# A change to a kernel

A Trainium2 kernel in Tile for eight cores. Each change is traced through the code before it is run; then its result is given, and at the end why.

## The inputs

From the reference program:

~~~python
D_MODEL = 1024
BATCH = 1
SEQ = 1024
DEPTH = 2
RMS_EPS = 1e-5
CONV_WIDTH = 4
MLSTM_HEADS = 4
MLSTM_DH = D_MODEL // (2 * MLSTM_HEADS)
MLSTM_W = MLSTM_HEADS * MLSTM_DH
MLSTM_CHUNK = 64
DIFF_HEADS = 4
DIFF_DH = D_MODEL // (4 * DIFF_HEADS)
DIFF_DV = 2 * DIFF_DH
DIFF_QK_W = DIFF_HEADS * DIFF_DH
DIFF_W = DIFF_HEADS * DIFF_DV
Q_BLOCK = 128
AB_SPLITS = (2 * MLSTM_W, MLSTM_W, MLSTM_W, MLSTM_HEADS, MLSTM_HEADS,
             2 * DIFF_QK_W, 2 * DIFF_QK_W, DIFF_W)
AB_IN = sum(AB_SPLITS)
AB_OUT_IN = MLSTM_W + DIFF_W
SSM_INNER = 2 * D_MODEL
SSM_HEADDIM = 64
SSM_HEADS = SSM_INNER // SSM_HEADDIM
SSM_STATE = 128
SSM_GROUPS = 8
SSM_HPG = SSM_HEADS // SSM_GROUPS
SSM_CONV_CH = SSM_INNER + 2 * SSM_GROUPS * SSM_STATE
SSM_IN = SSM_INNER + SSM_CONV_CH + SSM_HEADS
SSM_CHUNK = 64
D_FF = 4 * D_MODEL
kernel_name = "hybrid_mlstm_diffattn_mamba2"
~~~

The reference program's inputs, by name, type and shape, before any split over the cores:

~~~text
x: bfloat16 [1, 1024, 1024]
norm_mix_g: bfloat16 [2, 1024]
norm_mlp_g: bfloat16 [2, 1024]
ab_w_in: bfloat16 [1, 1024, 3592]
ab_conv_w: bfloat16 [1, 4, 1024]
ab_conv_b: bfloat16 [1, 1024]
ab_i_bias: bfloat16 [1, 4]
ab_f_bias: bfloat16 [1, 4]
ab_mnorm_g: bfloat16 [1, 512]
ab_lam_q1: bfloat16 [1, 64]
ab_lam_k1: bfloat16 [1, 64]
ab_lam_q2: bfloat16 [1, 64]
ab_lam_k2: bfloat16 [1, 64]
ab_dnorm_g: bfloat16 [1, 512]
ab_w_out: bfloat16 [1, 1024, 1024]
ssm_w_in: bfloat16 [1, 1024, 6176]
ssm_conv_w: bfloat16 [1, 4, 4096]
ssm_conv_b: bfloat16 [1, 4096]
ssm_dt_bias: bfloat16 [1, 32]
ssm_a_log: bfloat16 [1, 32]
ssm_d: bfloat16 [1, 32]
ssm_norm_g: bfloat16 [1, 2048]
ssm_w_out: bfloat16 [1, 2048, 1024]
mlp_w1: bfloat16 [2, 1024, 4096]
mlp_w2: bfloat16 [2, 4096, 1024]
final_g: bfloat16 [1024]
~~~

## The kernel

This version passes the check below. Parts that the changes do not touch are left out, as marked.

~~~python
import math
import ml_dtypes
import numpy as np
from concourse import bass, mybir
P = 128
BF = mybir.dt.bfloat16
F32 = mybir.dt.float32
A = mybir.ActivationFunctionType
O = mybir.AluOpType
AX = mybir.AxisListType
D = 1024
HT = 512
EPS = 1e-5
# ... lines 14 to 17 left out
LN_SET = "natural_log_exp_and_others"
# ... lines 19 to 36 left out
R_MQ, R_MK, R_MBQ, R_MBK, R_MG, R_DG = 0, 4, 8, 9, 10, 11
# ... lines 38 to 40 left out
class Net:
# ... lines 42 to 54 left out
    def after(self, inst, prev, sync=False):
# ... lines 56 to 62 left out
    def log1p_exp(self, out, x):
        nc = self.nc
        nc.scalar.preload_act_table_set(LN_SET)
        nc.scalar.activation(out, x, A.Exp)
        nc.scalar.activation(out, out, A.Ln, bias=self.one)
    def load_inputs(self):
# ... lines 69 to 76 left out
        nc.scalar.preload_act_table_set(LN_SET)
# ... lines 78 to 99 left out
        src = ins["ab_w_in"][0].rearrange("(k p) c -> p k c", p=P)
        base = pid * P + (pid // 4) * 1544
        nc.sync.dma_start(out=wab[:, :, 512:520], in_=src[:, :, 2048:2056])
        nc.sync.dma_start(out=wab[:, :, 384:512], in_=src[:, :, bass.ds(h4 * P + 1536, P)])
        for j in (2, 0, 1):
            nc.sync.dma_start(out=wab[:, :, P * j:P * j + P], in_=src[:, :, bass.ds(base + 512 * j, P)])
# ... lines 106 to 114 left out
        s.dma_start(out=early[R_MG:R_MG + 1, :], in_=ins["ab_mnorm_g"][0:1, hs])
# ... lines 116 to 132 left out
    def late_loads(self):
# ... lines 134 to 136 left out
        def row(r, src, n=1):
            self.after(s.dma_start(out=late[r - L0:r - L0 + n, :], in_=src), g)
# ... lines 139 to 166 left out
    def load_w1(self, l):
        self.w1[l] = self.cst.tile([P, 8, 512], BF, name="w1", tag="w1")
        src = self.ins["mlp_w1"][l].rearrange("(k p) c -> p k c", p=P)
        for j in range(4):
            self.chain(self.nc.sync.dma_start(out=self.w1[l][:, 2 * j:2 * j + 2, :], in_=src[:, 2 * j:2 * j + 2, :]))
    def load_spill(self):
        nc, w2, src = self.nc, self.w2[1], self.ins["mlp_w2"][1]
# ... lines 174 to 179 left out
        for k, t in enumerate(spots, 16):
            rows = src[P * k:P * k + P, :]
# ... lines 182 to 189 left out
    def load_ring(self, src, n, first=0):
        out = []
        for k in range(first, first + n):
            t = self.wpool.tile([P, D], BF, name="wr", tag="wr")
            self.chain(self.nc.sync.dma_start(out=t[:], in_=src[P * k:P * k + P, :]))
            out.append(t)
        return out
    def prep(self):
        nc, cst, wk = self.nc, self.cst, self.wk
        self.epsc = cst.tile([P, 4], F32, name="epsc")
        nc.vector.memset(self.epsc[:, 0:1], EPS)
# ... lines 201 to 209 left out
        for _ in range(3):
# ... lines 211 to 216 left out
        st = cst.tile([P, 5, 2], F32, name="st0")
        jk = wk.tile([P, D], BF, name="jkx", tag="dT", bufs=2)
        pts = {}
        def stat(i):
            nc.scalar.activation(jk[:], xs[i][:], A.Square, accum_out=st[:, i, 0:1])
            nc.scalar.activation(st[:, i, 1:2], st[:, i, 0:1], A.Ln, scale=1.0 / D, bias=self.eps)
            nc.scalar.activation(st[:, i, 1:2], st[:, i, 1:2], A.Exp, scale=-0.5)
        def scale(i):
# ... lines 225 to 229 left out
        def evac(i):
            p3 = pts[i][:].rearrange("p (k t) -> p k t", k=8)
            if i < 4:
# ... lines 233 to 236 left out
                for k in range(n, 8):
                    nc.scalar.activation(h0a[:, k, P * i:P * i + P], p3[:, k, :], A.Copy, scale=gcol[:, k:k + 1])
# ... lines 239 to 242 left out
        scale(0)
# ... lines 244 to 248 left out
        scale(1)
# ... lines 250 to 252 left out
        scale(2)
# ... lines 254 to 256 left out
        scale(4)
# ... lines 258 to 260 left out
        scale(3)
# ... lines 262 to 284 left out
    def own_rows(self):
        nc = self.nc
        px = self.pj(BF, D)
        for k in range(8):
            nc.tensor.transpose(px[:, P * k:P * k + P], self.xo[:, P * k:P * k + P], self.ident)
        p3 = px[:].rearrange("p (k t) -> p k t", k=8)
        for h in range(2):
            nc.scalar.copy(self.xres[h][:], p3[:, :, 64 * h:64 * h + 64])
# ... lines 293 to 298 left out
    def col(self, r):
        return self.ecols[:, r:r + 1] if r < L0 else self.lcols[:, r - L0:r - L0 + 1]
    def scale_w1(self, l, ks, eng):
        for k in ks:
            eng.tensor_scalar(
                self.w1[l][:, k, :], self.w1[l][:, k, :],
                self.col((R_GM0, R_GM1)[l] + k), None, op0=O.mult)
# ... lines 306 to 308 left out
    def send_ag(self, src, dst):
        s = self.next_sem()
        inc = self.cc.remote_dma_broadcast_einops(dst[:], src[:], remote_sem=s, repeat="R p k t -> S p k R t")
        self.cc.wait_inc(s, inc, acquire=[dst[:]])
        return dst
    def send_a2a(self, src, dst):
        s = self.next_sem()
        inc = self.cc.remote_dma_broadcast_einops(dst, src, remote_sem=s, rearrange="R p S f -> S p R f")
# ... lines 317 to 333 left out
        nc.vector.memset(self.raw[1][:, 0:3], 0.0)
        nc.vector.memset(self.vext[:, :, 128:129], 1.0)
        nc.vector.memset(self.pre[:, 0:1], 0.0)
    def mlstm_setup2(self):
        nc, pool = self.nc, self.mx
        h4 = self.pid % 4
        self.gb = pool.tile([P, 2], F32, name="gb")
        nc.vector.tensor_copy(self.gb[:, 0:1], self.small[:, bass.ds(h4, 1)])
        nc.vector.tensor_copy(self.gb[:, 1:2], self.small[:, bass.ds(h4 + 4, 1)])
        self.mdiag = pool.tile([P, 10, P], BF, name="mdiag")
        for j in range(10):
            nc.vector.tensor_scalar(self.mdiag[:, j, :], self.ident, self.col(R_MQ + j), None, op0=O.mult)
    def m_values(self, hf, st, b):
        nc, wk = self.nc, self.wk
        ev = self.h0[hf]
        nb = 4 * hf
        if b == 0:
            st["og", hf] = wk.tile([P, 4, P], F32, name="og", tag="th", bufs=2)
        pv = self.pn() if hf == 0 and b == 3 else self.pj()
        for k in range(8):
            self.mm(pv[:, 0:258], ev[:, k, 2 * b:2 * b + 2, :].rearrange("p r t -> p (r t)"),
                    self.wab[:, k, 256:514], k == 0, k == 7)
        nc.vector.tensor_copy(st["G"][:, :, nb + b:nb + b + 1], pv[:, 256:258].unsqueeze(2))
        nc.vector.tensor_copy(self.vext[:, nb + b, 0:128], pv[:, 0:128])
        nc.scalar.copy(st["og", hf][:, b, :], pv[:, 128:256])
    def s8(self, st, name):
        st[name] = self.wk.tile([P, 8], F32, name=name, tag=f"{name}8")
        return st[name]
    def m_gate1(self, st):
        nc = self.nc
        G = st["G"]
        f1 = self.s8(st, "f1")
        nc.vector.tensor_scalar(f1[:], G[:, 1, :], self.gb[:, 1:2], None, op0=O.add)
        na = self.s8(st, "na")
        nc.vector.scalar_tensor_tensor(na[:], f1[:], -1.0, f1[:], op0=O.mult, op1=O.min)
        nc.scalar.activation(na[:], na[:], A.Exp)
        nc.scalar.activation(na[:], na[:], A.Ln, bias=self.one)
        lf = self.s8(st, "lf")
        nc.vector.scalar_tensor_tensor(lf[:], f1[:], 0.0, na[:], op0=O.min, op1=O.subtract)
        nc.vector.tensor_tensor_scan(self.pre[:, 1:9], lf[:], self.zero.broadcast_to([P, 8]),
                                     self.pre[:, 0:1], op0=O.add, op1=O.add)
    def m_gate2(self, st):
        nc, wk = self.nc, self.wk
        pF = self.ps()
        self.mm(pF[:, 0:8], self.f_upper[:], st["lf"][:], True, False)
        self.mm(pF[:, 0:8], self.f_ones[:], self.pre[:, 0:8], False, True)
        F = self.s8(st, "F")
        nc.vector.tensor_copy(F[:], pF[:, 0:8])
        nc.vector.scalar_tensor_tensor(self.u[:], st["G"][:, 0, :], self.gb[:, 0:1], F[:], op0=O.add, op1=O.subtract)
        for hf in range(2):
            st["du", hf] = du = wk.tile([P, 4, P], F32, name="du", tag="du", bufs=2)
            for b in range(4):
                c = 4 * hf + b
                nc.vector.tensor_scalar(du[:, b, :], self.f_ident[:], self.u[:, c:c + 1], None, op0=O.mult)
        nc.vector.tensor_scalar(self.ub[:], self.u[:], LN_SCALE, None, op0=O.add)
    def m_gate3(self, hf, st):
        nc = self.nc
        pU = self.ps()
        self.mm(pU[:], self.f_ones[:], st["du", hf][:].rearrange("p b t -> p (b t)"), True, True)
        init = 0.0 if hf == 0 else self.Mb[0][:, 511:512]
        nc.vector.tensor_tensor_scan(self.Mb[hf][:], pU[:], self.zero.broadcast_to([P, HT]), init,
                                     op0=O.max, op1=O.max)
    def m_diag(self, hf, st):
        nc, wk = self.nc, self.wk
        u = self.u[:, 4 * hf:4 * hf + 4]
        dd = wk.tile([P, 4, P], F32, name="dd", tag="du", bufs=2)
        Mb3 = self.Mb[hf][:].rearrange("p (b t) -> p b t", b=4)
        nc.vector.tensor_tensor(dd[:], Mb3, u.unsqueeze(2).broadcast_to([P, 4, P]), op=O.subtract)
        nc.vector.tensor_scalar(dd[:], dd[:], 0.0, None, op0=O.max)
        st["ed", hf] = ed = wk.tile([P, 4, P], BF, name="ed", tag=f"ed{hf}")
        nc.scalar.activation(ed[:], dd[:], A.Exp, scale=-1.0, bias=self.lnsc)
    def m_mask(self, hf, st):
        ed = st["ed", hf]
        self.nc.gpsimd.tensor_tensor(ed[:], ed[:], self.upper.unsqueeze(1).broadcast_to([P, 4, P]), op=O.mult)
    def m_last(self, hf, st):
        nc = self.nc
        if "md" not in st:
            self.s8(st, "md")
        md = st["md"]
        for b in range(4):
# ... lines 414 to 425 stand in the diff
        st["go", hf] = go = self.wk.tile([P, 4, P], BF, name="go", tag=f"go{hf}")
        nc.scalar.activation(og[:], og[:], A.Tanh, scale=0.5)
        nc.gpsimd.tensor_scalar(go[:], og[:], 0.5, 0.5, op0=O.mult, op1=O.add)
    def m_proj(self, hf, qi):
        t0 = HT * hf
        ps = self.project(self.h0[hf], self.wab, P * qi)
        self.nc.scalar.copy(self.raw[qi][:, 3 + t0:3 + t0 + HT], ps[:])
    def m_conv(self, hf, qi):
        nc = self.nc
        t0 = HT * hf
        pc = self.pj()
        for j in range(4):
            self.mm(pc[:], self.mdiag[:, 4 * qi + j, :], self.raw[qi][:, t0 + j:t0 + j + HT], j == 0, False)
        self.mm(pc[:], self.mdiag[:, 8 + qi, :], self.one_row[:], False, True)
        th = self.wk.tile([P, HT], F32, name="th", tag="th", bufs=2)
        nc.scalar.activation(th[:], pc[:], A.Tanh, scale=0.5)
        nc.vector.scalar_tensor_tensor(self.qk[qi][:, t0:t0 + HT], th[:], 1.0, pc[:], op0=O.add, op1=O.mult)
    def m_exp(self, hf, st, js):
        nc, wk = self.nc, self.wk
        for j in js:
            e0 = max(j - 4 * hf + 1, 0) * P
            if e0 == HT:
                continue
            E = self.evB[1 - hf][:, j].rearrange("p r t -> p (r t)")
            nc.scalar.activation(E[:, e0:HT], self.Mb[hf][:, e0:HT], A.Exp, scale=-1.0, bias=self.ub[:, j:j + 1])
            st["E", hf, j] = E
    def m_score(self, hf, st, j):
        nc, wk = self.nc, self.wk
        t0 = HT * hf
        jb = j - 4 * hf
        c0 = max(jb, 0) * P
        e0 = max(jb + 1, 0) * P
        pS = self.ps()
        self.mm(pS[:, c0:HT], self.qk[1][:, P * j:P * j + P], self.qk[0][:, t0 + c0:t0 + HT], True, True)
        if j % 2 == 0:
            st["ptp"] = wk.tile([P, 2, HT], BF, name="ptp", tag=f"pb{j // 2 % 2}", bufs=2)
        pt = st["ptp"][:, j % 2, :]
        if e0 < HT:
            nc.vector.tensor_tensor(pt[:, e0:HT], pS[:, e0:HT], st["E", hf, j][:, e0:HT], op=O.mult)
        if jb >= 0:
            nc.vector.tensor_tensor(pt[:, c0:e0], pS[:, c0:e0], st["ed", hf][:, jb, :], op=O.mult)
        st.setdefault(("PT", hf), []).append(pt)
    def m_pv(self, hf, st):
        nc, wk = self.nc, self.wk
        nb = 4 * hf
        st["pN", hf] = pN = [self.pn(), self.pn()]
        ss = wk.tile([P, 4], F32, name="ss", tag=f"ss{hf}")
        junk = wk.tile([P, P], BF, name="jk", tag="jk")
        st["m", hf] = m = wk.tile([P, 4], F32, name="m", tag=f"m{hf}")
        for i in range(2):
            for b in (2 * i, 2 * i + 1):
                dst = pN[i][:, 129 * (b % 2):129 * (b % 2) + 129]
                for j in range(nb + b + 1):
                    self.mm(dst, st["PT", hf][j][:, P * b:P * b + P], self.vext[:, j, :], j == 0, j == nb + b)
            den = pN[i][:, 0:258].rearrange("p (b c) -> p b c", c=129)[:, :, 128]
            for c in (2 * i, 2 * i + 1):
                nc.scalar.activation(junk[:], pN[i][:, 129 * (c % 2):129 * (c % 2) + 128], A.Square,
                                     accum_out=ss[:, c:c + 1])
            mi = m[:, 2 * i:2 * i + 2]
            nc.scalar.activation(mi, den, A.Square)
# ... lines 486 to 512 stand in the diff
            self.m_values(0, st, b)
        self.early_cols()
        self.mlstm_setup2()
        for b in range(4):
            self.m_values(1, st, b)
# ... lines 518 to 523 stand in the diff
        self.m_sig(1, st)
        self.m_conv(0, 0)
        self.m_gate3(0, st)
        self.m_conv(0, 1)
        self.m_diag(0, st)
        self.m_exp(0, st, range(4))
        self.m_mask(0, st)
# ... lines 531 to 560 stand in the diff
        for _ in mo:
            pass
    def diff_lam(self):
        nc, pool = self.nc, self.mx
        pr = pool.tile([P, 2, 64], F32, name="lampr")
        nc.vector.tensor_tensor(pr[:, 0, :], self.lam4[:, 0, :], self.lam4[:, 1, :], op=O.mult)
        nc.vector.tensor_tensor(pr[:, 1, :], self.lam4[:, 2, :], self.lam4[:, 3, :], op=O.mult)
        s2 = pool.tile([P, 2], F32, name="lams2")
        nc.vector.tensor_reduce(s2[:], pr[:], axis=AX.X, op=O.add)
        nc.scalar.activation(s2[:], s2[:], A.Exp)
        self.nlam = pool.tile([P, 1], F32, name="nlam")
        nc.vector.tensor_tensor(self.nlam[:], s2[:, 1:2], s2[:, 0:1], op=O.subtract)
        nc.vector.tensor_scalar(self.nlam[:], self.nlam[:], -LAM_INIT, None, op0=O.add)
    def d_proj(self, hf, qi):
        nc = self.nc
        t0 = HT * hf
        dst = (self.QA, self.KA)[qi]
        ps = self.project(self.h0[hf], self.wab, P * qi)
        k = -0.125 if qi == 0 else 1.0
        nc.scalar.activation(dst[0][0:64, t0:t0 + HT], ps[0:64, :], A.Copy, scale=k)
        nc.vector.tensor_scalar(dst[1][0:64, t0:t0 + HT], ps[64:128, :], k, None, op0=O.mult)
    def d_values(self, hf):
        ev = self.h0[hf]
        nb = 4 * hf
        for i in range(2):
            pv = self.pj()
            for b in range(2):
                t = 2 * i + b
                for k in range(8):
                    self.mm(pv[:, P * b:P * b + P], ev[:, k, 2 * t:2 * t + 2, :].rearrange("p r t -> p (r t)"),
                            self.wab[:, k, 256:384], k == 0, k == 7)
            self.nc.scalar.copy(self.vext[:, nb + 2 * i:nb + 2 * i + 2, 0:128],
                                pv[:, 0:256].rearrange("p (b e) -> p b e", b=2))
            yield
    def d_mm(self, st, g, m):
        nc, wk = self.nc, self.wk
        ps = self.psum.tile([P, D], F32, name="sc", tag="sc", bufs=2)
        nm = wk.tile([P, 2], F32, name="nm", tag="nm", bufs=4)
        o = 0
        for i, blk in enumerate(g):
            nk = (blk + 1) * P
            for c in range(0, nk, HT):
                n = min(HT, nk - c)
                last = c + n == nk
                self.mm(ps[:, o + c:o + c + n], self.QA[m][0:66, P * blk:P * blk + P],
                        self.KA[m][0:66, c:c + n], True, not last)
                if last:
                    self.mm(ps[:, o + nk - P:o + nk], self.ident, self.future, False, True)
            nc.vector.tensor_reduce(nm[:, i:i + 1], ps[:, o:o + nk], axis=AX.X, op=O.min)
            o += nk
        st["sc", g, m] = ps, nm
    def d_exp(self, st, g, m):
        nc, wk = self.nc, self.wk
        ps, nm = st["sc", g, m]
        pb = wk.tile([P, D], BF, name=f"pb{m}", tag=f"pb{m}", bufs=2)
        l1 = wk.tile([P, 2], F32, name="l", tag="l", bufs=4) if m else None
        o = 0
        for i, blk in enumerate(g):
            nk = (blk + 1) * P
            l = l1[:, i:i + 1] if m else st["l0"][:, blk:blk + 1]
            nc.scalar.activation(pb[:, o:o + nk], ps[:, o:o + nk], A.Exp, scale=-1.0, bias=nm[:, i:i + 1],
                                 accum_out=l)
            o += nk
        st["P", g, m] = pb
        st["l1", g] = l1
    def d_coef(self, st, g):
        nc, wk = self.nc, self.wk
        n = len(g)
        b0 = min(g)
        rl = wk.tile([P, 2], F32, name="rl", tag="rl", bufs=2)
        nc.vector.reciprocal(rl[:, 0:n], st["l1", g][:, 0:n])
        cc = wk.tile([P, 2], F32, name="cc", tag="cc", bufs=2)
        nc.vector.tensor_scalar(cc[:, 0:n], st["l0"][:, b0:b0 + n], self.nlam[:], None, op0=O.mult)
        for i, blk in enumerate(g):
            st["dg", blk] = dg = wk.tile([P, P], BF, name="dg", tag="dg", bufs=2)
            nc.vector.tensor_scalar(dg[:], self.ident, cc[:, blk - b0:blk - b0 + 1], rl[:, i:i + 1],
                                    op0=O.mult, op1=O.mult)
    def d_turn_mm(self, st, g):
        P0, P1 = st["P", g, 0], st["P", g, 1]
        tiles = []
        o = 0
        for blk in g:
            tiles += [(blk, o + P * j) for j in range(blk + 1)]
            o += (blk + 1) * P
        pds = []
        for c in range(0, len(tiles), 4):
            pd = self.pj()
            for i, (blk, a) in enumerate(tiles[c:c + 4]):
                sl = slice(a, a + P)
                self.mm(pd[:, P * i:P * i + P], P0[:, sl], self.ident, True, False)
                self.mm(pd[:, P * i:P * i + P], P1[:, sl], st["dg", blk][:], False, True)
            pds.append((pd, P * c, P * len(tiles[c:c + 4])))
        st["pd", g] = pds
    def d_turn_copy(self, st, g):
        nc, wk = self.nc, self.wk
        dT = wk.tile([P, D], BF, name="dT", tag="dT", bufs=2)
        for gi, (pd, c, n) in enumerate(st["pd", g]):
            if gi == 0:
                nc.scalar.copy(dT[:, c:c + n], pd[:, 0:n])
            else:
                nc.vector.tensor_copy(dT[:, c:c + n], pd[:, 0:n])
        st["dT", g] = dT
    def d_pv(self, st, g):
        nc = self.nc
        pN = self.pj()
        o = 0
        for i, blk in enumerate(g):
            for j in range(blk + 1):
                self.mm(pN[:, P * i:P * i + P], st["dT", g][:, o:o + P], self.vext[:, j, 0:128], j == 0, j == blk)
                o += P
        for i, blk in enumerate(g):
            junk = self.wk.tile([P, P], BF, name="jk", tag="jk")
            nc.scalar.activation(junk[:], pN[:, P * i:P * i + P], A.Square, accum_out=st["ss"][:, blk:blk + 1])
            if len(g) == 1:
                st["hr", blk] = hr = st["hrt", blk // 4][:, blk % 4, :]
# ... lines 676 to 687 stand in the diff
    def d_hm(self, st, hm, blks):
        for blk in blks:
            self.nc.vector.tensor_scalar(hm[:, blk % 4, :], st["hr", blk], st["q"][:, blk:blk + 1], 1.0 - LAM_INIT,
                                         op0=O.mult, op1=O.mult)
    def d_send(self, hf, hm):
        nc = self.nc
        pT = self.pj(BF, D)
        for b in range(4):
            nc.tensor.transpose(pT[:, P * b:P * b + P], hm[:, b, :], self.ident)
        nc.scalar.activation(self.mo[hf], pT[:, 0:HT], A.Copy, scale=self.col(R_DG))
    def diff_arm(self):
        wk = self.wk
        st = {}
        st["l0"] = wk.tile([P, 8], F32, name="l0a", tag="l0a")
        st["ss"] = wk.tile([P, 8], F32, name="dss", tag="dss")
        for h in range(2):
            st["hrt", h] = wk.tile([P, 4, P], F32, name="hr", tag="du", bufs=2)
# ... lines 705 to 720 stand in the diff
        self.diff_lam()
        for i in range(n):
# ... lines 723 to 729 stand in the diff
            self.d_exp(st, gs[i], 1)
            if i > 0:
                self.d_turn_copy(st, gs[i - 1])
            if i + 1 < n:
# ... lines 734 to 744 stand in the diff
        self.d_send(1, hm)
        hm = wk.tile([P, 4, P], BF, name="hm", tag="hm")
        self.d_hm(st, hm, (2, 3, 0, 1))
        self.d_send(0, hm)
    def send_mo(self, hf):
        self.send_a2a(self.mo[hf].rearrange("p (s f) -> p s f", s=8), self.mrecv[hf][:])
    def mixer0(self):
        tc = self.tc
        nc = self.nc
        mx = self.mx
        self.vext = mx.tile([P, 8, 129], BF, name="vext")
        self.pre = mx.tile([P, 9], F32, name="pre")
        self.u = mx.tile([P, 8], F32, name="u")
        self.ub = mx.tile([P, 8], F32, name="ub")
        self.Mb = [mx.tile([P, HT], F32, name=f"Mb{j}") for j in range(2)]
        with tc.If(self.pid < 4) as c:
            with self.banked("pm", 3, 3, 2) as self.psum:
                self.mlstm_arm()
        with c.Else():
            with self.banked("pd", 0, 4, 0) as self.psum:
                self.diff_arm()
        self.send_mo(0)
        self.send_mo(1)
    def out_proj0(self, hf):
        mr = self.mrecv[hf]
        return self.out_proj(hf, self.w_out0, lambda k: mr[:, k, :], 8, self.xres[hf], 0)
    def out_proj(self, hf, w, rhs_k, nk, xin, l):
        return self.out_proj_evac(self.out_proj_mm(w, rhs_k, nk), hf, xin, l)
    def out_proj_mm(self, w, rhs_k, nk, ds=range(8), ps=None):
        ps = ps or self.ps()
        for d in ds:
            for k in range(nk):
                self.mm(ps[:, 64 * d:64 * d + 64], w[k][:, P * d:P * d + P], rhs_k(k), k == 0, k == nk - 1)
        return ps
    def out_proj_send(self, ps, hf, xin, l):
        nc, act = self.nc, self.act
        p3 = ps[:].rearrange("p (d t) -> p d t", d=8)
        xb = act.tile([P, 8, 64], BF, name=f"xb{l}_{hf}", tag=f"xb{hf}")
        nc.vector.tensor_tensor(xb[:], p3, xin[:], op=O.add)
        self.send_ag(xb, self.ev1[l][hf])
    def out_proj_keep(self, ps, hf, xin, l):
        x1 = self.act.tile([P, 8, 64], F32, name=f"x1{l}_{hf}", tag=f"x1{hf}")
        self.nc.vector.tensor_tensor(x1[:], ps[:].rearrange("p (d t) -> p d t", d=8), xin[:], op=O.add)
        return x1
    def out_proj_evac(self, ps, hf, xin, l):
        self.out_proj_send(ps, hf, xin, l)
        return self.out_proj_keep(ps, hf, xin, l)
    def square(self, x):
        sq = self.act.tile([P, 8, 64], BF, name="sqx", tag="sqx", bufs=2)
        self.nc.scalar.activation(sq[:], x[:], A.Square)
        return sq
    def sumsq(self, sq):
        ps = self.ps()
        for d in range(8):
            self.mm(ps[:, 0:64], self.ones, sq[:, d, :], d == 0, d == 7)
        return ps
    def mlp_s1(self, l, hf):
        nc, act = self.nc, self.act
        ev = self.ev1[l][hf]
        hid = act.tile([P, 8, 4, 64], BF, name="hid", tag=f"hid{hf}")
        for f in range(4):
            ps = self.pj()
            for k in range(8):
                self.mm(ps[:], self.w1[l][:, k, P * f:P * f + P], self.rhs(ev, k), k == 0, k == 7)
            r = act.tile([P, HT], BF, name="rl", tag="rl", bufs=2)
            nc.scalar.activation(r[:], ps[:], A.Relu)
            r3 = r[:].rearrange("p (s t) -> p s t", s=8)
            nc.vector.tensor_tensor(hid[:, :, f, :], r3, r3, op=O.mult)
            if f < 3:
                yield
        self.send_a2a(hid[:].rearrange("p s f t -> p s (f t)"), self.hrecv[l][hf][:])
    def mlp_rr(self, sq):
        nc = self.nc
        pss = self.sumsq(sq)
        rr = self.act.tile([P, 64], F32, name="rr", tag="rr", bufs=2)
        nc.vector.tensor_scalar(rr[:], pss[:, 0:64], 1.0 / D, EPS, op0=O.mult, op1=O.add)
        nc.vector.reciprocal(rr[:], rr[:])
        return rr
    def mlp_s2(self, l, hf, x1, rr, out):
        nc, act = self.nc, self.act
# ... lines 825 to 835 left out
        x2 = act.tile([P, 8, 64], F32, name=f"x2{l}_{hf}", tag=f"x2{hf}")
        nc.vector.tensor_tensor(x2[:], p3, rr[:].unsqueeze(1).broadcast_to([P, 8, 64]), op=O.mult)
        nc.vector.tensor_tensor(x2[:], x2[:], x1[:], op=O.add)
        out.append(x2)
    def rstd(self, sq):
# ... lines 841 to 843 left out
        nc.scalar.activation(rs[:], pss[:, 0:64], A.Ln, scale=1.0 / D, bias=self.eps)
        nc.scalar.activation(rs[:], rs[:], A.Exp, scale=-0.5)
# ... lines 846 to 852 left out
    def ssm_load(self):
        nc, ins, cst, pid = self.nc, self.ins, self.cst, self.pid
        w = self.sp.tile([P, 8, 772], BF, name="wss", tag="wss")
        src = ins["ssm_w_in"][0].rearrange("(k p) c -> p k c", p=P)
        self.chain(nc.sync.dma_start(out=w[:, :, 0:256], in_=src[:, :, bass.ds(pid * 256, 256)]))
        self.chain(nc.sync.dma_start(out=w[:, :, 256:260], in_=src[:, :, bass.ds(pid * 4 + 6144, 4)]))
        self.chain(nc.sync.dma_start(out=w[:, :, 260:516], in_=src[:, :, bass.ds(pid * 256 + 2048, 256)]))
        self.chain(nc.sync.dma_start(out=w[:, :, 516:644], in_=src[:, :, bass.ds(pid * 128 + 4096, 128)]))
        self.chain(nc.sync.dma_start(out=w[:, :, 644:772], in_=src[:, :, bass.ds(pid * 128 + 5120, 128)]))
        self.wss = w
    def ssm_scale(self):
        for k in range(8):
            self.nc.vector.tensor_scalar(self.wss[:, k, :], self.wss[:, k, :], self.col(R_GX1 + k), None, op0=O.mult)
    def ssm_setup(self):
        nc, sp = self.nc, self.sp
        self.sdiag = sp.tile([P, 20, P], BF, name="sdiag")
        for j in range(20):
            nc.vector.tensor_scalar(self.sdiag[:, j, :], self.ident, self.col(R_ST + j), None, op0=O.mult)
        sm = self.small
        self.Aneg = sp.tile([P, 4], F32, name="Aneg")
        nc.scalar.activation(self.Aneg[:], sm[:, 12:16], A.Exp)
# ... lines 874 to 887 left out
    def ssm_begin(self, sts):
# ... lines 889 to 893 left out
        for hf, st in enumerate(sts):
            c = slice(4 * hf, 4 * hf + 4)
# ... lines 896 to 900 left out
    def ssm_z(self, hf, st):
        nc = self.nc
        ev = self.ev2[hf]
        for c in range(4):
# ... lines 905 to 909 left out
            nc.vector.tensor_tensor(self.dt[:, 4 * hf + c, :], pz[:, 256:260], self.small[:, 8:12], op=O.add)
            yield
    def ssm_dt(self, hf):
        nc = self.nc
        c = slice(4 * hf, 4 * hf + 4)
        dt, na, dA, dh, dl = (t[:, c, :] for t in (self.dt, self.na, self.dA, self.dh, self.dl))
        nc.vector.scalar_tensor_tensor(na, dt, -1.0, dt, op0=O.mult, op1=O.min)
        if hf == 1:
            nc.scalar.preload_act_table_set(LN_SET)
        nc.scalar.activation(na, na, A.Exp)
        nc.scalar.activation(na, na, A.Ln, bias=self.one)
        nc.scalar.preload_act_table_set(EXP_SET)
        nc.vector.scalar_tensor_tensor(dt, dt, 0.0, na, op0=O.max, op1=O.add)
# ... lines 923 to 926 left out
    def ssm_ex(self, hf):
# ... lines 928 to 931 left out
        self.nc.scalar.activation(self.ex[:, :, 4 * hf:4 * hf + 4, :].rearrange("p a c h -> p a (c h)"),
                                  pe[:, 0:48].rearrange("p (a n) -> p a n", a=3), A.Exp)
    def keep_warm(self, n):
        pw = self.pj()
        for _ in range(n):
# ... lines 937 to 942 left out
    def silu(self, dst, src):
# ... lines 944 to 948 left out
        self.nc.scalar.activation(th[:], src, A.Tanh, scale=0.5)
        self.nc.vector.scalar_tensor_tensor(dst, th[:], 1.0, src, op0=O.add, op1=O.mult)
# ... lines 951 to 965 left out
    def ssm_seg(self, c, st):
# ... lines 967 to 971 left out
        self.nc.scalar.activation(dec[:].rearrange("p h t -> p (h t)"), pseg[:], A.Exp)
    def ssm_chunks(self, hf, st):
        nc, sk = self.nc, self.sk
        xc, zs, ex, dth, ss = (st[n] for n in ("xc", "zs", "ex", "dth", "ss"))
        cs = [slice(P * c, P * c + P) for c in range(4)]
# ... lines 977 to 995 left out
        nc.scalar.activation(BT[:], pxb[:, 0:HT], A.Copy, scale=0.25)
# ... lines 997 to 1015 left out
        for c in range(4):
            Sb.append(self.Sb)
            if not (hf == 1 and c == 3):
                src = pl[c // 2][:, 256 * (c % 2):256 * (c % 2) + 256].rearrange("p (h e) -> p h e", h=4)
                old, new = self.S
                for h in range(4):
                    nc.vector.scalar_tensor_tensor(new[:, h, :], old[:, h, :], ex[2][:, c, h:h + 1], src[:, h, :],
                                                   op0=O.mult, op1=O.add)
# ... lines 1024 to 1031 left out
        py = []
# ... lines 1033 to 1045 left out
        def evac(q):
# ... lines 1047 to 1063 left out
            nc.vector.tensor_tensor(y2[:, c0:], y2[:, c0:], py[q][:, c0:], op=O.add)
# ... lines 1065 to 1068 left out
        def root(q):
            p = slice(2 * q, 2 * q + 2)
            nc.vector.tensor_scalar(q2[:, p], ss[:, p], 1.0 / 256, 4.0 * EPS, op0=O.mult, op1=O.add)
            nc.gpsimd.tensor_tensor(q2[:, p], q2[:, p], self.neghalf[:, p], op=O.pow)
        def scale(q):
            for c in (2 * q, 2 * q + 1):
                nc.vector.tensor_scalar(yz[:, c, :], yz[:, c, :], q2[:, c:c + 1], None, op0=O.mult)
        def turn(q):
            if q == 0:
                st["pT"] = self.ps(BF, D)
            pT = st["pT"]
            for c in (2 * q, 2 * q + 1):
                for i in range(2):
                    nc.tensor.transpose(pT[:, HT * i + P * c:HT * i + P * c + P], yz[:, c, P * i:P * i + P],
                                        self.ident)
            for i in range(2):
                o = HT * i + 256 * q
                src = pT[:, o:o + 256].rearrange("p (s t) -> p s t", s=4)
                nc.scalar.activation(so[:, 4 * q:4 * q + 4, i, :], src, A.Copy, scale=self.col(R_SG + i))
        for fn, q in ((evac, 0), (squares, 0), (evac, 1), (root, 0), (squares, 1), (root, 1), (scale, 0),
                      (scale, 1), (turn, 0), (turn, 1)):
# ... lines 1090 to 1092 left out
    def final(self, hf, x1, rr):
# ... lines 1094 to 1109 left out
        for a, b in ((0, 8),) if hf == 0 else ((0, 4), (4, 6), (6, 7), (7, 8)):
# ... lines 1111 to 1126 left out
            nc.vector.tensor_tensor(x[:, a:b, :], x[:, a:b, :], x1[:, a:b, :], op=O.add)
# ... lines 1128 to 1131 left out
            if n > 1:
                sm = self.sk.tile([P, 2, 64], BF, name="sm4", tag="cbm" if a else "BT")
                with nc.allow_low_precision("each partial sum is rounded like its terms"):
                    nc.vector.tensor_reduce(sm[:], sq[:, a:b].rearrange("p d c t -> p c t d"), axis=AX.X, op=O.add)
# ... lines 1136 to 1141 left out
        nc.scalar.activation(q[:], pss[:, 0:1], A.Ln, scale=1.0 / D, bias=self.eps)
        nc.scalar.activation(q[:], q[:], A.Exp, scale=-0.5)
# ... lines 1144 to 1159 left out
    def run(self):
# ... lines 1161 to 1165 left out
        ):
# ... lines 1167 to 1174 left out
            self.mo = [self.mo2[:, j, :] for j in range(2)]
# ... lines 1176 to 1194 left out
    def back(self):
# ... lines 1196 to 1204 left out
        for hf in range(2):
            for i, _ in enumerate(self.mlp_s1(0, hf)):
# ... lines 1207 to 1213 left out
        for _ in self.mlp_s2(0, 0, x1[0], rr[0], x2):
            pass
        nc.scalar.preload_act_table_set(LN_SET)
        sq2 = [self.square(x2[0])]
        for i, _ in enumerate(self.mlp_s2(0, 1, x1[1], rr[1], x2)):
# ... lines 1219 to 1235 left out
        for i, _ in enumerate(self.ssm_z(0, sA)):
# ... lines 1237 to 1240 left out
        A_, B_ = (lambda: next(ca, None)), (lambda: next(cb, None))
# ... lines 1242 to 1262 left out
        next(zb)
        A_()
        next(zb)
        A_()
        next(zb)
        next(zb)
# ... lines 1269 to 1301 left out
        def op1_mm(hf, ds=range(8), ps=None):
# ... lines 1303 to 1314 left out
        for _ in range(4):
            B_()
        self.keep_warm(8)
        for _ in range(5):
# ... lines 1319 to 1321 left out
        next(s1)
# ... lines 1323 to 1325 left out
        for _ in cb:
            pass
        next(s1)
        rr = [self.mlp_rr(sq3[0])]
        for _ in s1:
# ... lines 1331 to 1334 left out
        for _ in range(4):
            next(fin[0])
        for i, _ in enumerate(self.mlp_s1(1, 1)):
            if i == 1:
                rr.append(self.mlp_rr(sq3[1]))
        nc.scalar.preload_act_table_set(LN_SET)
        for _ in range(4):
            next(fin[0])
        fin.append(self.final(1, x3[1], rr[1]))
        next(fin[1])
        for _ in fin[0]:
            pass
        for _ in fin[1]:
# ... lines 1348 to 1350 left out
~~~

## The check

Each version is built for the chip and then run in the instruction-level simulator with its race detector on. The run must end, and the outputs must be finite and agree with the reference within bounds. A version can fail by a data race, a semaphore race, a deadlock, NaN or inf, wrong values, a read of memory that it has not written, or a refusal by the build. The simulator fills memory that was never written with NaN and refuses most reads of bytes that still belong to an earlier tile. Tile gives a tile its slot at its first write; tiles of one tag take their slots in the order in which the code first writes them, while other ready work may be reordered; a deadlock over slots is found when the kernel is built.

## Change 1, to the kernel above

~~~diff
--- before.py
+++ after.py
@@ -414,12 +414,15 @@
             junk = self.wk.tile([P, P], BF, name="jkf", tag="jkf", bufs=2)
             nc.vector.scalar_tensor_tensor(junk[:], self.Mb[hf][:, P * b:P * b + P], 1.0, self.f_ident[:],
                                            op0=O.mult, op1=O.mult, accum_out=md[:, 4 * hf + b:4 * hf + b + 1])
-    def m_gate4(self, st):
-        nc = self.nc
-        ng = self.s8(st, "ng")
-        nc.vector.tensor_tensor(ng[:], st["F"][:], st["md"][:], op=O.add)
-        nc.vector.tensor_scalar(ng[:], ng[:], -1.0, 40.0, op0=O.mult, op1=O.min)
-        nc.scalar.activation(ng[:], ng[:], A.Exp, scale=2.0)
+    def m_gate4(self, hf, st):
+        nc = self.nc
+        if "ng" not in st:
+            self.s8(st, "ng")
+        sl = slice(4 * hf, 4 * hf + 4)
+        ng = st["ng"][:, sl]
+        nc.vector.tensor_tensor(ng, st["F"][:, sl], st["md"][:, sl], op=O.add)
+        nc.vector.tensor_scalar(ng, ng, -1.0, 40.0, op0=O.mult, op1=O.min)
+        nc.scalar.activation(ng, ng, A.Exp, scale=2.0)
     def m_sig(self, hf, st):
         nc = self.nc
         og = st["og", hf]
@@ -486,27 +489,26 @@
             nc.vector.tensor_tensor(mi, mi, st["ng"][:, nb + 2 * i:nb + 2 * i + 2], op=O.max)
             nc.vector.scalar_tensor_tensor(mi, mi, EPS * P, ss[:, 2 * i:2 * i + 2], op0=O.mult, op1=O.add)
             yield
-    def m_out(self, hf, st):
+    def m_out(self, hf, st, groups=((0, 1), (2, 3))):
         nc = self.nc
         m = st["m", hf]
         hm = self.wk.tile([P, 4, P], BF, name="hm", tag="hm")
         pT = self.ps(BF, D)
-        for i in range(2):
-            mi = m[:, 2 * i:2 * i + 2]
+        for g in groups:
+            mi = m[:, g[0]:g[-1] + 1]
             nc.scalar.activation(mi, mi, A.Ln, scale=1.0 / P)
             nc.scalar.activation(mi, mi, A.Exp, scale=-0.5)
-            for b in (2 * i, 2 * i + 1):
-                src = st["pN", hf][i][:, 129 * (b % 2):129 * (b % 2) + 128]
+            for b in g:
+                src = st["pN", hf][b // 2][:, 129 * (b % 2):129 * (b % 2) + 128]
                 nc.vector.scalar_tensor_tensor(hm[:, b, :], src, m[:, b:b + 1], st["go", hf][:, b, :],
                                                op0=O.mult, op1=O.mult)
             yield
-            for b in (2 * i, 2 * i + 1):
+            for b in g:
                 nc.tensor.transpose(pT[:, P * b:P * b + P], hm[:, b, :], self.ident)
-            nc.scalar.activation(self.mo[hf][:, 256 * i:256 * i + 256], pT[:, 256 * i:256 * i + 256], A.Copy,
-                                 scale=self.col(R_MG))
+            sl = slice(P * g[0], P * g[-1] + P)
+            nc.scalar.activation(self.mo[hf][:, sl], pT[:, sl], A.Copy, scale=self.col(R_MG))
     def mlstm_arm(self):
         st = {}
-        self.nc.scalar.preload_act_table_set(LN_SET)
         st["G"] = self.wk.tile([P, 2, 8], F32, name="G", tag="G8")
         self.mlstm_setup()
         for b in range(4):
@@ -518,6 +520,7 @@
         self.m_gate1(st)
         self.m_proj(0, 0)
         self.nc.scalar.preload_act_table_set(EXP_SET)
+        self.own_rows()
         self.m_gate2(st)
         self.m_proj(0, 1)
         self.m_sig(0, st)
@@ -531,30 +534,36 @@
         self.m_gate3(1, st)
         self.m_proj(1, 0)
         self.m_last(0, st)
-        self.m_exp(1, st, range(4))
-        for j in range(4):
+        self.m_gate4(0, st)
+        for j in range(3):
             self.m_score(0, st, j)
         self.m_proj(1, 1)
+        self.m_conv(1, 0)
+        self.m_score(0, st, 3)
+        self.m_exp(1, st, range(2))
+        self.m_conv(1, 1)
         self.m_diag(1, st)
         self.m_mask(1, st)
-        self.m_conv(1, 0)
-        self.m_exp(1, st, range(4, 8))
-        self.m_last(1, st)
-        self.m_gate4(st)
-        self.m_conv(1, 1)
+        self.m_exp(1, st, range(2, 8))
+        self.m_score(1, st, 0)
+        self.m_score(1, st, 1)
         for _ in self.m_pv(0, st):
             pass
         self.nc.scalar.preload_act_table_set(LN_SET)
-        for j in range(4):
-            self.m_score(1, st, j)
-        self.own_rows()
+        self.m_score(1, st, 2)
+        self.m_score(1, st, 3)
+        mo = self.m_out(0, st, (range(4),))
+        next(mo)
+        self.m_last(1, st)
+        self.m_gate4(1, st)
         self.m_score(1, st, 4)
-        for _ in self.m_out(0, st):
+        self.m_score(1, st, 5)
+        for _ in mo:
             pass
-        for j in range(5, 8):
-            self.m_score(1, st, j)
         pv, mo = self.m_pv(1, st), self.m_out(1, st)
         next(pv)
+        self.m_score(1, st, 6)
+        self.m_score(1, st, 7)
         next(mo)
         next(pv)
         next(mo)
@@ -676,12 +685,12 @@
                 nc.scalar.copy(hr, pN[:, 0:P])
             else:
                 st["hr", blk] = pN[:, P * i:P * i + P]
+    def d_norm_pre(self, st):
+        st["q"] = self.wk.tile([P, 8], F32, name="dq", tag="dq")
+        self.nc.vector.scalar_tensor_tensor(st["q"][:], st["l0"][:], EPS * P, st["l0"][:], op0=O.mult, op1=O.mult)
     def d_norm(self, st, a, b):
-        nc, wk = self.nc, self.wk
-        if "q" not in st:
-            st["q"] = wk.tile([P, 8], F32, name="dq", tag="dq")
-        q, l0 = st["q"][:, a:b], st["l0"][:, a:b]
-        nc.vector.scalar_tensor_tensor(q, l0, EPS * P, l0, op0=O.mult, op1=O.mult)
+        nc = self.nc
+        q = st["q"][:, a:b]
         nc.vector.tensor_tensor(q, q, st["ss"][:, a:b], op=O.add)
         nc.scalar.activation(q, q, A.Ln, scale=1.0 / P)
         nc.scalar.activation(q, q, A.Exp, scale=-0.5)
@@ -705,16 +714,13 @@
         va, vb = self.d_values(0), self.d_values(1)
         gs = [(3,), (2,), (7,), (6,), (5,), (4,), (1, 0)]
         n = len(gs)
-        fill = {0: lambda: (next(va, None), self.d_proj(1, 0)),
-                1: lambda: self.d_proj(1, 1),
-                2: lambda: next(vb),
-                3: lambda: next(vb)}
+        fill = {0: lambda: self.d_proj(1, 0), 1: lambda: self.d_proj(1, 1)}
+        spare = {1: va, 2: va, 3: vb, 4: vb}
         def first(i):
             self.d_mm(st, gs[i], 0)
         self.d_proj(0, 0)
         self.d_proj(0, 1)
         self.own_rows()
-        next(va)
         first(0)
         self.d_exp(st, gs[0], 0)
         self.early_cols()
@@ -723,7 +729,7 @@
             self.d_mm(st, gs[i], 1)
             if i in fill:
                 fill[i]()
-            if i > 1:
+            if i > 1 and i + 1 < n:
                 self.d_pv(st, gs[i - 2])
             if i > 0:
                 self.d_turn_mm(st, gs[i - 1])
@@ -734,11 +740,15 @@
                 first(i + 1)
                 self.d_exp(st, gs[i + 1], 0)
             self.d_coef(st, gs[i])
+            if i in spare:
+                next(spare[i], None)
+        self.d_pv(st, gs[n - 3])
+        self.d_turn_mm(st, gs[n - 1])
+        self.d_norm_pre(st)
+        self.d_turn_copy(st, gs[n - 1])
         self.d_pv(st, gs[n - 2])
-        self.d_turn_mm(st, gs[n - 1])
-        self.d_turn_copy(st, gs[n - 1])
+        self.d_pv(st, gs[n - 1])
         self.d_norm(st, 2, 8)
-        self.d_pv(st, gs[n - 1])
         hm = wk.tile([P, 4, P], BF, name="hm", tag="hm")
         self.d_hm(st, hm, range(4, 8))
         self.d_norm(st, 0, 2)
~~~

### Trace

1. Hunks in order.
- `m_gate4` gains `hf`, makes `ng` once, and works on columns 4hf to 4hf+3 of `F`, `md`, `ng`.
- `m_out` gains `groups`; it touches `m`, `hm`, `pT` (a `ps` bank), `pN`, `mo[hf]`.
- `mlstm_arm` drops its first `preload_act_table_set(LN_SET)`.
- `own_rows` moves up to before `m_gate2`; it uses one `pj` tile, `xo`, `xres`.
- The second-half schedule is rearranged: scores, convs, exps, `m_pv`, `m_out`; tags `pb0`, `pb1`, `hm`, `th`, `ps`, `pn`.
- `d_norm_pre` is split from `d_norm`; it touches `q`, `l0`.
- `diff_arm`: `fill` loses the value steps, `spare = {1: va, 2: va, 3: vb, 4: vb}` takes them over, and `next(va)` before the loop goes; `vext` is touched.
- The loop's `d_pv` is skipped on the last trip, `spare` is stepped after `d_coef`, and the tail is reordered.

2. `m_gate4`: are the halves of `md` written before they are read? `m_last(0, st)` fills `md[:, 0:4]` by `accum_out=md[:, 4 * hf + b:4 * hf + b + 1]`, then `m_gate4(0, st)` reads 0:4. `m_last(1, st)` fills 4:8 directly before `m_gate4(1, st)`. `F` is written eight wide in `m_gate2`. `m_pv(0)` reads `ng` 0:4 after the first call, and `m_pv(1)` reads 4:8 after the second. The `if "ng" not in st` line keeps one tile for both. Every column has its writer first.

3. `m_out` with `(range(4),)`: `g[0]` is 0 and `g[-1]` is 3, so `mi = m[:, 0:4]`; `b // 2` gives pN tiles 0,0,1,1, and `sl` is columns 0 to 511. `m_pv(0)` has been exhausted by then, so all four columns of `m` exist. With the default groups the slices are 0:256 and 256:512, as before. The indices agree.

4. Table sets. Can `m_gate1` find Exp and Ln without the dropped preload? `load_inputs` calls `preload_act_table_set(LN_SET)`, `prep` prints Square, Ln, Exp and Copy, and the diff arm starts with no preload of its own. The Trainium skill's ScalarE page says the exp-and-ln set holds both functions and that the back end places a load before any activation needing one. `m_gate4(1)` uses Exp after the later LN_SET preload, also held there. The Tanh of `m_conv(1, 1)` is issued before that preload.

5. `own_rows` early: its `pj` tile is written by eight transposes and read out by two `nc.scalar.copy` calls, so it frees without depending on later code. The load of `xo` is in left-out lines, but its use early in the other arm is printed, and Tile makes the wait.

6. Scores. `ptp` tags: (0,0-1) takes a slot of `pb0`, (0,2-3) a slot of `pb1`, (1,0-1) the second of `pb0`, (1,2-3) the second of `pb1`; (1,4-5) needs the slot of (0,0-1), whose readers in `m_pv(0)` are already emitted. `m_score(0, st, 3)` comes before any `m_score(1, ...)`, so `st["ptp"]` still names the tile of j=2. `m_score(1, st, 0)` reads `qk[0][:, 512:]`, from `m_conv(1, 0)`, emitted earlier. `m_exp(1, st, range(2))` and `range(2, 8)` cover j 0 to 6; at j=7, `e0 == HT` skips, and the score then does not use E.

7. Does the first `next(pv)` for half 1 need scores 6 and 7? For i=0, b=0 runs j 0 to 4 and b=1 runs j 0 to 5. The PT list holds six entries, 0 to 5. Blocks 2 and 3 (j up to 7) are emitted at the second `next(pv)`, after the two scores. `pN` of half 1 waits for reads by `m_out(0)`, which is already exhausted. No slot cycle appears in this arm.

8. `spare` in `diff_arm`: which blocks of `vext` exist at each `d_pv`? `d_values` has its `yield` inside `for i in range(2)`, so each `next` writes two blocks: `self.vext[:, nb + 2 * i:nb + 2 * i + 2, 0:128]`. The first step of `va` gives blocks 0 and 1, the second 2 and 3; `vb` gives 4,5 and then 6,7. The loop order is `d_mm`, `fill`, `d_pv(gs[i - 2])`, `d_turn_mm`, `d_exp`, `d_turn_copy`, `first(i + 1)`, `d_coef`, `spare`.
- Trip 0: `fill[0]` is only `d_proj(1, 0)`; 0 is not a key of `spare`. Nothing is written to `vext`.
- Trip 1: no `d_pv`; at the end `next(va)` writes blocks 0 and 1.
- Trip 2: `d_pv(st, gs[0])` with `gs[0] = (3,)` runs `for j in range(blk + 1)`, j 0 to 3, reading `self.vext[:, j, 0:128]`. Only 0 and 1 are written. Blocks 2 and 3 are written at the end of this trip.

9. Could scheduling or another writer rescue that read? Tile derives dependencies from the order of the code: the read comes first, so the later ScalarE copy waits for the matmul, not the other way round. The mLSTM arm writes these blocks in `m_values`, but it stands under `tc.If(self.pid < 4)` and does not run on a core that takes the Else. All of `diff_arm` before the loop is printed and holds no memset of `vext`. In the old text `next(va)` stood before the loop and `fill[0]` stepped it again, so four blocks existed by trip 2. On cores 4 to 7 the matmul for j=2 therefore reads bytes that nobody has written in this tile.

10. The same at trip 4: `gs[2] = (7,)` reads j 0 to 7, while `vb` has been stepped once, at the end of trip 3 (blocks 4 and 5). Blocks 6 and 7 come after that trip's `d_pv`. Trip 3, `gs[1] = (2,)`, needs 0 to 2, and these are present.

11. Rest of the tail. On trip 6 `d_pv(gs[4])` is skipped and done after the loop; the `dT` tiles of `gs[4]` and `gs[5]` are both live, two slots, and the `dT` of `gs[6]` is written after `d_pv(st, gs[n - 3])`, which frees one. `d_norm_pre` reads all eight columns of `l0`; the seven groups cover blocks 0 to 7 through `d_exp(..., 0)`. `d_norm(2, 8)` reads `ss` 2 to 7 after their `d_pv`. The group (1, 0) stays in its `pj` bank until the last `d_hm`, and the four-bank `pj` tag still has room for `d_send`. Nothing further fails here.

12. Weighing. The mLSTM rearrangement holds on the printed lines. The diff arm reads `vext` blocks 2 and 3 one trip before their writer, and later blocks 6 and 7, on every schedule. The simulator would show it as an unwritten read; if it let the NaN flow, it would reach `pN`, `ss` and the outputs. The read comes first, so the forecast is a read of memory never written, with NaN as the second possibility.

Verdict before the run: it reads memory that it has not written, or goes out of bounds (chance of passing: 3 in 100).

### Result

The version read memory that it had not written, or went out of bounds.

~~~text
concourse.bass_interp.WorkerFailure: Worker process crashed during simulation: 5 (exit code 1), 6 (exit code 1), 7 (exit code 1), 8 (exit code 1)
Worker 5 raised RuntimeError: Attempt to read data for sbuf tensor vext_382 (id: 83) accessed memory that's uninitialized
(The other workers' errors are in this exception's `raised`, and on stderr.)
~~~

## Trying a fix

Steps 8 to 10 found this fault: `vext_382` is the tile `vext`, and workers 5 to 8 fit cores 4 to 7, which take `diff_arm`. The trip-2 read lacks blocks 2 and 3, and trip 4 lacks 6 and 7. Each `spare` key must be one lower.

~~~diff
--- before.py
+++ after.py
@@ -716,5 +716,5 @@
         n = len(gs)
         fill = {0: lambda: self.d_proj(1, 0), 1: lambda: self.d_proj(1, 1)}
-        spare = {1: va, 2: va, 3: vb, 4: vb}
+        spare = {0: va, 1: va, 2: vb, 3: vb}
         def first(i):
             self.d_mm(st, gs[i], 0)
~~~

Blocks 0 to 3 now exist after trip 1, before `d_pv` of (3,) on trip 2, and blocks 4 to 7 after trip 3, before (7,) on trip 4. Each value step takes one `pj` tile and reads it out at once, so the number of tiles is unchanged and no slot cycle appears. The first fault may have hidden one in the reordered tail or in the mLSTM arm; the printed lines show none. Chance of passing: 90 in 100.

The patched version passed the check.

The pass confirms that four value blocks before trip 2 and eight before trip 4 are enough. The patched version was not run on a chip. It cures the fault and gives up no part of the change. "Each `spare` key must be one lower" is too strong: stepping `spare` before the loop's `d_pv`, with its keys kept, gives the same counts. No run tested the rearranged tail or mLSTM arm alone.

## Why change 1 failed

Tile takes its dependencies from the order of the code, so a copy that comes after a read waits for that read and cannot supply it. Before the change, `next(va)` ahead of the loop and the steps in `fill`, which ran before `d_pv` within each trip, protected these reads.

A chip would be harmed too: the matmul would take whatever bytes lie there into the attention output. Not run.

The trace in hindsight. Steps 8 and 9 decided it: one `next(va)` by trip 2 against four blocks needed, and no other writer in that arm. Step 10's second place recounts correctly, has the same cause and goes with the same repair. Step 12 is false where it puts the read of blocks 2 and 3 "one trip before their writer": as step 8 says, the writer stands at the end of the same trip, after that trip's `d_pv`.

Step 6 holds where it says that at j=7 "`e0 == HT` skips", since e0 is 4 * 128 = 512.

The patched version keeps the rest of the change, and its pass bears out, for the simulator, the mLSTM rearrangement and the tail as a whole. Step 5 rested on left-out lines for the load of `xo`, step 4 partly on left-out setup.

To carry over. When generator steps that fill a buffer are moved to other trips of a pipelined loop, count the blocks written before each consumer in the order of the code, those written earlier in its own trip included, and compare with the largest index that the consumer reads there.
